# A change to a kernel

A Trainium2 kernel in raw Bass for eight cores. Each change is traced through the code before it is run; then its result is given, and at the end why.

## The inputs

From the reference program:

~~~python
D_MODEL = 1024
BATCH = 4
SEQ = 4096
DEPTH = 1
DEC_BATCH = 16
DEC_SEQ = 32
CHUNK = 64
GLA_HEADS = 4
GLA_DK = 128
GLA_DV = 256
GLA_KEY = GLA_HEADS * GLA_DK
GLA_VAL = GLA_HEADS * GLA_DV
GLA_RANK = 16
GLA_TAU = 16.0
CONV_DIM = D_MODEL
CONV_W = 3
D_FF = -(-8 * D_MODEL // (3 * 256)) * 256
N_MOD = 6
EPS = 1e-6
IN_SIZES = (GLA_KEY, GLA_KEY, GLA_VAL, GLA_VAL, GLA_RANK, CONV_DIM, CONV_DIM, CONV_DIM, D_MODEL, D_MODEL)
IN_DIM = sum(IN_SIZES)
def setup_inputs(seed: int = 0) -> dict:
    key = jax.random.key(seed)
    ks = jax.random.split(key, 24)
    f32 = jnp.float32
    D = D_MODEL
    def nrm(k, shape, scale):
        return jax.random.normal(k, shape, f32) * scale
    return {
        'x_prompt': nrm(ks[0], (BATCH, SEQ, D), 1.0),
        'x_sample': nrm(ks[1], (DEC_BATCH, DEC_SEQ, D), 1.0),
        'c_prompt': nrm(ks[2], (BATCH, D), 1.0),
        'c_sample': nrm(ks[3], (DEC_BATCH, D), 1.0),
        'state_gla': nrm(ks[4], (DEPTH, DEC_BATCH, GLA_HEADS, GLA_DK, GLA_DV), 0.5),
        'cache_conv': nrm(ks[5], (DEPTH, DEC_BATCH, CONV_W - 1, CONV_DIM), 1.0),
        'w_mod': nrm(ks[6], (DEPTH, D, N_MOD * D), 0.5 * D ** -0.5),
        'b_mod': nrm(ks[7], (DEPTH, N_MOD * D), 0.02),
        'norm1_g': 1.0 + nrm(ks[8], (DEPTH, D), 0.02),
        'w_in': nrm(ks[9], (DEPTH, D, IN_DIM), D ** -0.5),
        'w_alpha': nrm(ks[10], (DEPTH, GLA_RANK, GLA_KEY), GLA_RANK ** -0.5),
        'b_alpha': nrm(ks[11], (DEPTH, GLA_KEY), 0.02),
        'gla_norm_g': 1.0 + nrm(ks[12], (DEPTH, GLA_DV), 0.02),
        'w_gla_out': nrm(ks[13], (DEPTH, GLA_VAL, D), GLA_VAL ** -0.5),
        'conv_w': nrm(ks[14], (DEPTH, CONV_W, CONV_DIM), CONV_W ** -0.5),
        'conv_b': nrm(ks[15], (DEPTH, CONV_DIM), 0.02),
        'w_conv_out': nrm(ks[16], (DEPTH, CONV_DIM, D), CONV_DIM ** -0.5),
        'w_o': nrm(ks[17], (DEPTH, D, D), D ** -0.5),
        'norm2_g': 1.0 + nrm(ks[18], (DEPTH, D), 0.02),
        'w_ffn_in': nrm(ks[19], (DEPTH, D, 2 * D_FF), D ** -0.5),
        'w_ffn_out': nrm(ks[20], (DEPTH, D_FF, D), D_FF ** -0.5),
        'norm_f_g': 1.0 + nrm(ks[21], (D,), 0.02),
    }
~~~

## The kernel

This version passes the check below. Parts that the changes do not touch are left out, as marked.

~~~python
# ... lines 1 to 3 stand in the diff
import concourse.mybir as mybir
from concourse.bass_utils import run_bass_kernel_spmd
F32 = mybir.dt.float32
BF16 = mybir.dt.bfloat16
AF = mybir.ActivationFunctionType
ALU = mybir.AluOpType
AX = mybir.AxisListType
D = 1024
KT = 8
IN_DIM = 8208
DFF = 2816
NH = 4
EPS = 1e-6
O_Q, O_K, O_V, O_G, O_A, O_CB, O_CC, O_CH, O_GA, O_GB = 0, 512, 1024, 2048, 3072, 3088, 4112, 5136, 6160, 7184
# ... lines 18 to 21 left out
TM = 2112
TX = 2114
GRP = [(0, 512), (512, 384), (896, 384), (1280, 384), (1664, 448)]
NG = 5
GTILES = [[0, 1, 2, 3], [4, 5, 6], [7, 8, 9], [10, 11, 12], [13, 14, 15, 16]]
TGRP = [g for g in range(NG) for _ in GTILES[g]]
NPB = 4
FM_PARTS = [("q", 4), ("k", 4), ("cb", 8), ("cc", 8), ("ch", 8), ("ga", 8), ("gb", 8), ("go", 8), ("co", 8), ("f1", 44), ("md", 32)]
FM_OFF = {}
_o = 0
for _n, _c in FM_PARTS:
    FM_OFF[_n] = _o
    _o += _c
N_FM = _o
class Reg:
    __slots__ = ("name", "lw", "rd", "ov")
    def __init__(self, name):
        self.name = name
        self.lw = None
        self.rd = []
        self.ov = []
def overlap(a, b):
    a.ov.append(b)
    b.ov.append(a)
class Op:
    __slots__ = ("eng", "fn", "deps", "signal", "count", "dma", "dsem", "dval", "idx", "tag", "pos")
# ... lines 48 to 53 left out
        self.dma = dma
        self.dsem = None
        self.dval = 0
class Prog:
# ... lines 58 to 64 left out
    def op(self, eng, fn, reads=(), writes=(), dma=False, pe_acc=False):
# ... lines 66 to 116 left out
    def emit(self, nc, es, final_wait_eng="sp"):
        sems = {e: es.enter_context(nc.semaphore("s_" + e)) for e in self.ENGS}
        dsems = {e: [es.enter_context(nc.semaphore("d_%s%d" % (e, i))) for i in range(self.NDMA[e])]
# ... lines 120 to 164 left out
def build():
# ... lines 166 to 172 left out
    xp = din("xp", (NPB * 512, D))
# ... lines 174 to 178 left out
    wfm_d = din("wfm", (N_FM, 128, KT * 128))
    wa_d = din("wa", (128, KT * 16))
    w_mod = din("w_mod", (D, 6 * D))
    w_in = din("w_in", (D, IN_DIM))
    w_alpha = din("w_alpha", (16, 512))
# ... lines 184 to 195 left out
    cp_o = dout("cp", (2, D))
    ss_o = dout("ss", (2, NH, 128, 256))
    cs_o = dout("cs", (4, D))
    es = ExitStack()
    with es:
        def sb(name, shape, dt=F32):
            return es.enter_context(nc.sbuf_tensor("sb_" + name, list(shape), dt))
        NW = 13
        wring = sb("wring", (128, NW, 1024), BF16)
        wregs = [Reg("w%d" % i) for i in range(NW)]
        held = set()
        wctr = [0]
        A0 = 0
        C0 = KT * TX * 2
        B0 = 17 * 4096
        D0 = B0 + KT * TM * 2
# ... lines 212 to 215 left out
        def view(off, nbytes, dt=BF16):
            v = arena[:, off // 2:(off + nbytes) // 2]
            return v if dt == BF16 else v.bitcast(F32)
        def mreg(name, ranges, grp_):
            r = Reg(name)
            regions.append((r, ranges, grp_))
            return r
# ... lines 223 to 226 left out
        hT = view(A0, KT * TX * 2).rearrange("p (k t) -> p k t", k=KT)
        r_hT = fm_regs("hT", A0, KT, TX, GRP, "hT")
        r_hTh = mreg("hTh", [(A0 + (k * TX + TM) * 2, A0 + (k * TX + TX) * 2) for k in range(KT)], "hT")
# ... lines 230 to 246 left out
        actT = view(D0, 11 * TM * 2).rearrange("p (k t) -> p k t", k=11)
        r_act = fm_regs("act", D0, 11, TM, GRP, "act")
        def ring(name, off, nbytes, n, grp_, dt=BF16):
            vs, rs = [], []
            for i in range(n):
                vs.append(view(off + i * nbytes, nbytes, dt))
# ... lines 253 to 272 stand in the diff
            kdP.append(view(o_, 4096).rearrange("p (h t) -> p h t", h=NH))
            r_kdP.append([mreg("kdP%d_%d" % (i, h), [(o_ + h * 1024, o_ + (h + 1) * 1024)], "pre") for h in range(NH)])
        bcP, r_bcP = [], []
        for i in range(2):
# ... lines 277 to 283 stand in the diff
        bcM, r_bcM = ring("bcM", D0, TM * 4, 2, "gate", F32)
        aT = view(D0 + 40960, TM * 2)
        r_aT = [mreg("aT%d" % i, [(D0 + 40960 + c0 * 2, D0 + 40960 + (c0 + n) * 2)], "gate") for i, (c0, n) in enumerate([(i * 512, 512) for i in range(4)] + [(TP, 64)])]
        gsg, r_gsg = ring("gsg", D0, 2048, 17, "gsg")
        gB1 = view(D0 + 34816, 8192, F32).rearrange("p (a d) -> p a d", a=2)
        r_gB1 = [mreg("gB1_%d" % i, [(D0 + 34816 + i * 4096, D0 + 34816 + (i + 1) * 4096)], "gB1") for i in range(2)]
# ... lines 290 to 297 stand in the diff
        vtm, r_vtm = ring("vtm", U0 + 4096, 2048, 2, "gla")
        ojunk = view(U0 + 14336, 2048)
        r_ojunk = [mreg("ojunk%d" % h, [(U0 + 14336 + h * 512, U0 + 14336 + (h + 1) * 512)], "gla") for h in range(NH)]
        grow = view(U0, 8192, F32).rearrange("p (a d) -> p a d", a=2)
        r_grow = [mreg("grow%d" % i, [(U0 + i * 4096, U0 + (i + 1) * 4096)], "grow") for i in range(2)]
        ubr, r_ubr = ring("ubr", U0 + 8192, 2056, 2, "conv", F32)
        NU4 = 2 + GRP[4][1] - 64 + 34 * 2
# ... lines 305 to 310 stand in the diff
        r_gB2 = [mreg("gB2_%d" % i, [(U0 + 8192 + i * 4096, U0 + 8192 + (i + 1) * 4096)], "late") for i in range(2)]
        for ia in range(len(regions)):
            ra, rga, ga_ = regions[ia]
            for ib in range(ia + 1, len(regions)):
                rb, rgb, gb_ = regions[ib]
                if ga_ != gb_ and any(l1 < h2 and l2 < h1 for (l1, h1) in rga for (l2, h2) in rgb):
                    overlap(ra, rb)
        wa = sb("wa", (128, KT, 16), BF16); r_wa = Reg("wa")
        walpha = sb("walpha", (16, 512), BF16); r_walpha = Reg("walpha")
# ... lines 320 to 327 left out
        cTf = sb("cTf", (128, KT, 3)); r_cTf = Reg("cTf")
        cTb = sb("cTb", (128, KT, 3), BF16); r_cTb = Reg("cTb")
        modT = sb("modT", (128, 4, KT, 3)); r_modT = [Reg("modT%d" % i) for i in range(4)]
        consts = sb("consts", (128, 4)); r_consts = Reg("consts")
        onesb = sb("onesb", (128, 1), BF16); r_onesb = Reg("onesb")
        nbal = sb("nbal", (128, 4)); r_nbal = Reg("nbal")
# ... lines 334 to 340 stand in the diff
        rstdo = sb("rstdo", (128, 2, 4)); r_rstdo = [Reg("rstdo%d" % i) for i in range(2)]
        prevS = sb("prevS", (128, KT, 4)); r_prevS = Reg("prevS")
        ulastS = sb("ulastS", (128, KT, 4)); r_ulastS = Reg("ulastS")
        ulastP = sb("ulastP", (128, KT, 2)); r_ulastP = Reg("ulastP")
        aTp = sb("aTp", (16, 2, 512), BF16); r_aTp = [Reg("aTp%d" % i) for i in range(2)]
        NT4 = 4
        tmpB = sb("tmpB", (128, NT4, 512)); r_tmpB = [Reg("tmpB%d" % i) for i in range(NT4)]
        psum = es.enter_context(nc.psum_tensor("psum", [128, 8, 512], F32))
        r_ps = [Reg("ps%d" % i) for i in range(8)]
        ps_ctr = [0]
        def newbank():
            i = ps_ctr[0] % 8
            ps_ctr[0] += 1
            return i
# ... lines 355 to 360 left out
        def psf(b):
            return psum[:, b, :]
        def psf2(b):
            return psum[:, b:b + 2, :].rearrange("p a b -> p (a b)")
        def psb(b):
            return psum[:, b, :].bitcast(BF16)
        sel = sb("sel", (3, 2, 128)); r_sel = Reg("sel")
        ctr = {}
        def rot(name, n):
            i = ctr.get(name, 0) % n
            ctr[name] = ctr.get(name, 0) + 1
            return i
        def dma(eng, out, in_, reads, writes):
            return P.op(eng, lambda e: e.dma_start(out=out, in_=in_), reads=reads, writes=writes, dma=True)
        def act(out, in_, func, reads, writes, bias=None, scale=None, accum_out=None):
            kw = {}
            if bias is not None:
                kw["bias"] = bias
            if scale is not None:
                kw["scale"] = scale
            if accum_out is not None:
                kw["accum_out"] = accum_out
            return P.op("act", lambda e: e.activation(out=out, in_=in_, func=func, **kw), reads=reads, writes=writes)
        def tt(out, in0, in1, op, reads, writes, eng="dve"):
            return P.op(eng, lambda e: e.tensor_tensor(out=out, in0=in0, in1=in1, op=op), reads=reads, writes=writes)
        def ts(out, in0, s1, s2, op0, op1, reads, writes, eng="dve"):
            if s2 is None:
                return P.op(eng, lambda e: e.tensor_scalar(out=out, in0=in0, scalar1=s1, scalar2=None, op0=op0), reads=reads, writes=writes)
            return P.op(eng, lambda e: e.tensor_scalar(out=out, in0=in0, scalar1=s1, scalar2=s2, op0=op0, op1=op1), reads=reads, writes=writes)
        def stt(out, in0, scalar, in1, op0, op1, reads, writes, eng="dve"):
            return P.op(eng, lambda e: e.scalar_tensor_tensor(out=out, in0=in0, scalar=scalar, in1=in1, op0=op0, op1=op1), reads=reads, writes=writes)
        def cp(out, in_, reads, writes, eng="dve"):
            return P.op(eng, lambda e: e.tensor_copy(out=out, in_=in_), reads=reads, writes=writes)
        def mm(out, lhsT, rhs, start, stop, reads, writes):
            return P.op("pe", lambda e: e.matmul(out, lhsT=lhsT, rhs=rhs, start=start, stop=stop), reads=reads, writes=writes)
        def tr(out, in_, ident, reads, writes):
            return P.op("pe", lambda e: e.transpose(out=out, in_=in_, identity=ident), reads=reads, writes=writes)
        class W:
# ... lines 399 to 401 left out
            def lhs(self, k):
                return wring[:, self.s, k * 128:(k + 1) * 128]
            def row(self, c0, n):
                return wring[:, self.s, c0:c0 + n]
        def wslot():
            while True:
                s = wctr[0] % NW
# ... lines 409 to 417 stand in the diff
            dma("pool", wring[:, s, :], src, reads=[], writes=[wregs[s]])
            return W(s)
        def run(g):
            for _ in g:
                pass
        def interleave(*gens):
# ... lines 424 to 430 left out
        def merge(gens):
            lists = [g for g in gens if g is not None]
            while lists:
                for g in list(lists):
                    try:
                        next(g)
                    except StopIteration:
                        lists.remove(g)
        def spread(gens):
            todo = [[g, n, 0] for g, n in gens]
            while todo:
                e = min(todo, key=lambda x: (x[2] + 0.5) / x[1])
                try:
                    next(e[0])
                    e[2] += 1
                except StopIteration:
                    todo.remove(e)
        def chain(*gens):
            for g in gens:
                yield from g
# ... lines 451 to 460 left out
        cp(cTb[:], cTf[:], [r_cTf], [r_cTb])
        ts(nbal[:], vecs[:, V_BAL:V_BAL + 4], -1.0, None, ALU.mult, None, [r_vecs], [r_nbal])
        cp(identb[:], identf[:], [r_identf], [r_identb])
        def setup_late():
            dma("sp", rmask[:], rmask_d[:, :], [], [r_rmask])
            dma("sp", maskT[:], maskT_d[:, :], [], [r_maskT])
# ... lines 467 to 474 stand in the diff
                    u = wfm("md", pi * 8 + kk)
                    b = bank()
                    for k in range(KT):
# ... lines 478 to 483 stand in the diff
                    for s_ in range(3):
                        stt(modT[:, mi, :, s_], modT[:, mi, :, s_], 1.0, vecs[:, voff:voff + 8], ALU.add, ALU.mult,
                            [r_modT[mi], r_vecs], [r_modT[mi]])
        def mod_tm_gen():
            cp(sel[0:3, 0, :], identf[0:3, 0:1].broadcast_to([3, 128]), [r_identf], [r_sel])
            cp(sel[0:3, 1, 0:32], identf[0:3, 1:2].broadcast_to([3, 32]), [r_identf], [r_sel])
            cp(sel[0:3, 1, 32:64], identf[0:3, 2:3].broadcast_to([3, 32]), [r_identf], [r_sel])
            for six, gB, r_gB, bo in ((2, gB1, r_gB1, 0), (5, gB2, r_gB2, D)):
                dma("sp", grow[0:3, 1, :], bcp_d[0:3, bo:bo + D], [], [r_grow[1]])
                for k in range(KT):
                    u = wrow(w_mod[k * 128:(k + 1) * 128, six * D:(six + 1) * D])
                    for hf in range(2):
                        mm(psf(6 + hf)[0:3, :], cTb[:, k, :], u.row(hf * 512, 512), k == 0, k == KT - 1, [r_cTb, u.reg], [r_ps[6 + hf]])
                    yield
                for hf in range(2):
                    tt(grow[0:3, 0, hf * 512:(hf + 1) * 512], psf(6 + hf)[0:3, :], grow[0:3, 1, hf * 512:(hf + 1) * 512], ALU.add, [r_ps[6 + hf], r_grow[1]], [r_grow[0]])
                yield
                for ty in range(2):
                    R = 128 if ty == 0 else 64
                    for hf in range(2):
                        b = 6 + hf
# ... lines 505 to 510 stand in the diff
            n = len(tiles)
# ... lines 512 to 519 stand in the diff
            yield
            for j, (xi, xo, R) in enumerate(srcs):
                act(xnP[xo][0:R, :], xin[xi][0:R, :], AF.Square, [r_xin[xi]], [r_xnP[xo], r_ssq[gi]], accum_out=ssq[0:R, gi * 4 + j:gi * 4 + j + 1])
                yield
            act(rstd[:, c0:c1], ssq[:, c0:c1], AF.Ln, [r_ssq[gi], r_consts], [r_rstd[gi]], scale=1.0 / D, bias=consts[:, 0:1])
            act(rstd[:, c0:c1], rstd[:, c0:c1], AF.Exp, [r_rstd[gi]], [r_rstd[gi]], scale=-0.5)
# ... lines 526 to 530 left out
        def norm_b(i, dst, dregs, col0):
# ... lines 532 to 534 left out
            for kp in range(4):
# ... lines 536 to 543 left out
                for kk in range(2):
                    k = kp * 2 + kk
                    runs = [(0, np_, 0)]
                    if ns:
                        runs += [(np_, 32, 1), (np_ + 32, 32, 2)]
                    for (c, n, seq) in runs:
# ... lines 550 to 556 stand in the diff
                yield
        def norm_t(i):
            if i < NPB:
                return norm_b(i, hTp[i % 3], r_hTp[i % 3], 0)
            g = i - NPB
# ... lines 562 to 568 stand in the diff
            st = pb % 2
            b = newbank()
            for k in range(KT):
                mm(psf(b)[0:16, :], wa[:, k, :], hTp[pb % 3][:, k, :], k == 0, k == KT - 1, [r_wa, r_hTp[pb % 3][k]], [r_ps[b]])
            cp(aTp[:, st, :], psf(b)[0:16, :], [r_ps[b]], [r_aTp[st]])
            yield
            for h in range(NH):
                ti = rot("tmpB", NT4)
                b = newbank()
                mm(psf(b), walpha[:, h * 128:(h + 1) * 128], aTp[:, st, :], True, True, [r_walpha, r_aTp[st]], [r_ps[b]])
                act(tmpB[:, ti, :], psf(b), AF.Exp, [r_ps[b], r_nbal], [r_tmpB[ti]], scale=-1.0, bias=nbal[:, h:h + 1])
                act(tmpB[:, ti, :], tmpB[:, ti, :], AF.Ln, [r_tmpB[ti], r_consts], [r_tmpB[ti]], bias=consts[:, 1:2])
                P.op("dve", lambda e, h=h, ti=ti: e.tensor_tensor_scan(out=bcP[st][:, h, :], data0=consts[:, 1:2].broadcast_to([128, 512]), data1=tmpB[:, ti, :],
# ... lines 582 to 589 stand in the diff
            for h in range(NH):
                b = newbank()
                for k in range(KT):
                    mm(psf(b), wk[h].lhs(k), hTp[pb % 3][:, k, :], k == 0, k == KT - 1, [wk[h].reg, r_hTp[pb % 3][k]], [r_ps[b]])
                ti = rot("tmpB", NT4)
# ... lines 595 to 636 stand in the diff
                    tr(psb(b)[:, k * 128:(k + 1) * 128], Gbf[h][:, k * 128:(k + 1) * 128], identb[:, :], [r_Gbf[h], r_identb], [r_ps[b]])
                tt(GT[:, :, h * 128:(h + 1) * 128], psb(b).rearrange("p (k d) -> p k d", k=KT), modT[:, 1, :, 0:1].broadcast_to([128, KT, 128]), ALU.mult,
                   [r_ps[b], r_modT[1]], [r_GT])
                yield
            b = newbank()
            ti = rot("tmpB", NT4)
# ... lines 643 to 658 left out
        def gate_a():
            for gi_, (c0, n) in enumerate(GRP):
                b = newbank()
                for k in range(KT):
                    mm(psf(b)[0:16, 0:n], wa[:, k, :], hT[:, k, c0:c0 + n], k == 0, k == KT - 1, [r_wa, r_hT[k][gi_]], [r_ps[b]])
                rg = [r_aT[i] for i, (a0, an) in enumerate(GG) if a0 < c0 + n and c0 < a0 + an]
                cp(aT[0:16, c0:c0 + n], psf(b)[0:16, 0:n], [r_ps[b]], rg)
                yield
        def gate_h(h):
            bi = h % 2
            for i, (c0, n) in enumerate(GG):
                ti = rot("tmpB", NT4)
                b = newbank()
                mm(psf(b)[:, 0:n], walpha[:, h * 128:(h + 1) * 128], aT[0:16, c0:c0 + n], True, True, [r_walpha, r_aT[i]], [r_ps[b]])
                act(tmpB[:, ti, 0:n], psf(b)[:, 0:n], AF.Exp, [r_ps[b], r_nbal], [r_tmpB[ti]], scale=-1.0, bias=nbal[:, h:h + 1])
                act(tmpB[:, ti, 0:n], tmpB[:, ti, 0:n], AF.Ln, [r_tmpB[ti], r_consts], [r_tmpB[ti]], bias=consts[:, 1:2])
                m0 = 0 if n == 512 else 512
                P.op("dve", lambda e, c0=c0, n=n, m0=m0, ti=ti: e.tensor_tensor_scan(out=bcM[bi][:, c0:c0 + n], data0=rmask[:, m0:m0 + n], data1=tmpB[:, ti, 0:n],
                                                                                     initial=0.0, op0=ALU.mult, op1=ALU.add),
                     reads=[r_rmask, r_tmpB[ti]], writes=[r_bcM[bi]])
                yield
            act(eb[:, h, 0:16], bcM[bi][:, 127:TP:128], AF.Exp, [r_bcM[bi]], [r_eb[h]], scale=-1.0 / 16)
            act(eb[:, h, 16:18], bcM[bi][:, TP + 31:TM:32], AF.Exp, [r_bcM[bi]], [r_eb[h]], scale=-1.0 / 16)
        def qk_h(h, wq, wk):
            bi = h % 2
            for w_, OUT, r_OUT, is_q in ((wq, qdT, r_qd, True), (wk, kdT, r_kd, False)):
                for gi_, (c0, n) in enumerate(GRP):
# ... lines 686 to 688 left out
                    ti = rot("tmpB", NT4)
# ... lines 690 to 697 left out
        def g_gen(wg):
            for t in range(17):
                c0, R = tile_cols(t)
                g_ = TGRP[t]
                for hf in range(2):
# ... lines 703 to 705 left out
                    ti = rot("tmpB", NT4)
# ... lines 707 to 711 left out
        def mbank():
            return [2, 3, 6, 7][rot("mbank", 4)]
        def gla_V(t, wv, hf):
            c0, R = tile_cols(t)
            g_ = TGRP[t]
            if hf == 0:
                gst[t]["vi"] = rot("vtm", 2)
            vi = gst[t]["vi"]
# ... lines 720 to 729 stand in the diff
            gst[t] = {"si": si}
            bA, bB = 4, 5
            for h in range(NH):
                mm(psf(bA)[0:R, h * R:(h + 1) * R], kdT[:, h, c0:c0 + R], qdT[:, h, c0:c0 + R], True, True, [r_kd[h][t], r_qd[h][t]], [r_ps[bA]])
            for h in range(NH):
                tr(psb(bB)[0:R, h * 128:(h + 1) * 128], kdT[:, h, c0:c0 + R], identb[:, :], [r_kd[h][t], r_identb], [r_ps[bB]])
            mk, r_mk = (maskT, r_maskT) if R == 128 else (maskS, r_maskS)
# ... lines 737 to 749 stand in the diff
            gst[t]["ob"] = [0, 1]
            for h in range(NH):
                bo = gst[t]["ob"][h // 2]
                ob = psf(bo)[:, (h % 2) * 256:(h % 2 + 1) * 256]
                mm(ob[0:R, :], sTm[si][0:R, h * R:(h + 1) * R], vtm[vi][0:R, h * 256:(h + 1) * 256], True, False, [r_sTm[si], r_vtm[vi]], [r_ps[bo]])
                if t < NPT:
                    mm(ob[0:R, :], qdT[:, h, c0:c0 + R], Sbf[:, h, :], False, True, [r_qd[h][t], r_Sbf[h]], [r_ps[bo]])
                else:
                    for s in range(2):
                        mm(ob[32 * s:32 * s + 32, :], qdT[:, h, c0 + 32 * s:c0 + 32 * s + 32], Sbfs[:, s, h, :], False, True,
                           [r_qd[h][t], r_Sbfs[s]], [r_ps[bo]])
        def gla_U(t):
            for h in range(NH):
                pv = psf(4 + h // 2)[:, (h % 2) * 256:(h % 2 + 1) * 256]
                if t == 0:
# ... lines 765 to 775 stand in the diff
            so = rot("so", 2)
            gst[t]["so"] = so
            for h in range(NH):
                if t < NPT - 1:
                    act(Sbf[:, h, :], S32[:, h, :], AF.Copy, [r_S32[h], r_eb[h]], [r_Sbf[h]], scale=eb[:, h, t:t + 1])
# ... lines 781 to 803 left out
        def gla_gen(wv):
# ... lines 805 to 808 left out
            for step in range(n + 3):
# ... lines 810 to 815 left out
                if a is not None:
                    gla_V(a, wv, 0)
                    yield
                    gla_V(a, wv, 1)
                    yield
                if b is not None:
# ... lines 822 to 829 stand in the diff
                        gla_U(b)
                    if d is not None:
                        gla_C(d)
                    yield
                    yield from gla_N(b)
# ... lines 835 to 839 left out
        def conv_gen(bank):
            n4 = GRP[4][1] - 64
            Us = ub4[:, 2 + n4:NU4].rearrange("p (s t) -> p s t", s=2)
            for c in range(KT):
# ... lines 844 to 897 left out
                for g in range(4):
                    cu(g)
                    cx, r_cx = taps(g)
                    yield
                    cv(g, cx, r_cx)
                    if g == 3:
                        cx, r_cx = taps(4)
# ... lines 905 to 919 stand in the diff
                for g, (c0, n) in enumerate(GRP):
                    prev = None
                    for i in range(2):
                        wg_, wy = ws[2 * i], ws[2 * i + 1]
                        bg = bank()
                        for k in range(KT):
                            mm(psf(bg)[:, 0:n], wg_.lhs(k), hT[:, k, c0:c0 + n], k == 0, k == KT - 1, [wg_.reg, r_hT[k][g]], [r_ps[bg]])
                        ti = rot("tmpB", NT4)
# ... lines 928 to 944 left out
        def wo_gen(wo, filler):
            xv = [xnb_[0], xnb_[1]] + [tmpB[:, i, :].bitcast(BF16) for i in range(2)]
            xg = [r_xnb[0], r_xnb[1], r_tmpB[0], r_tmpB[1]]
            st = {}
# ... lines 949 to 960 left out
            def stats(t):
# ... lines 962 to 964 left out
                xi = rot("xnb4", 4)
# ... lines 966 to 969 left out
            def scale(t):
                R = tile_cols(t)[1]
                xi, gi = st[t]
                ts(xv[xi][0:R, :], xres[0:R, t, :], rstd[0:R, gi * 4:gi * 4 + 1], None, ALU.mult, None, r_xres[t] + [r_rstd[gi]], [xg[xi]])
            def post(t):
                c0, R = tile_cols(t)
                g_ = TGRP[t]
                xi, gi = st[t]
                for (k0, nk, on_act) in ((0, 4, True), (4, 2, True), (6, 2, False)):
# ... lines 979 to 982 left out
                    for kk in range(nk):
                        k = k0 + kk
                        for (co, nn, seq) in ([(0, 128, 0)] if R == 128 else [(0, 32, 1), (32, 32, 2)]):
                            o_ = h2T[:, k, c0 + co:c0 + co + nn]
# ... lines 987 to 1004 left out
        def ffn1_gen(part):
            for j in range(11):
                jj = part * 11 + j
                w1, w2 = wfm("f1", jj), wfm("f1", 22 + jj)
                for g, (c0, n) in enumerate(GRP):
# ... lines 1010 to 1012 left out
                    ti = rot("tmpB", NT4)
# ... lines 1014 to 1019 left out
        def ffn2_gen(part):
# ... lines 1021 to 1026 left out
            st = {}
# ... lines 1028 to 1032 left out
            for t in range(17):
# ... lines 1034 to 1046 left out
                if part == 1:
                    gi = rot("ssq", 4)
                    sc = gi * 4
                    st[t] = gi
                    xi = rot("xnb", 2)
                    act(xnb_[xi][0:R, :], xres[0:R, t, :], AF.Square, r_xres[t], [r_xnb[xi], r_ssq[gi]], accum_out=ssq[0:R, sc:sc + 1])
                    act(rstd[0:R, sc:sc + 1], ssq[0:R, sc:sc + 1], AF.Ln, [r_ssq[gi], r_consts], [r_rstd[gi]], scale=1.0 / D, bias=consts[0:R, 0:1])
                    act(rstd[0:R, sc:sc + 1], rstd[0:R, sc:sc + 1], AF.Exp, [r_rstd[gi]], [r_rstd[gi]], scale=-0.5)
                yield
# ... lines 1056 to 1097 stand in the diff
            else:
                interleave(qk_h(h, wq[h], wk[h]), pre_final_a())
            if h + 2 < NH:
                wq.append(wfm("q", h + 2))
# ... lines 1102 to 1128 stand in the diff
        wo = [wrow(w_o[k * 128:(k + 1) * 128, :]) for k in range(KT)]
        f1 = ffn1_gen(0)
        run(wo_gen(wo, f1))
        run(f1)
        run(ffn2_gen(0))
        run(ffn1_gen(1))
# ... lines 1135 to 1142 left out
def prepare_inputs(ncores, x_prompt, x_sample, c_prompt, c_sample, state_gla, cache_conv, w_mod, b_mod, norm1_g,
# ... lines 1144 to 1170 left out
    parts = []
# ... lines 1172 to 1183 left out
    wfm = np.ascontiguousarray(np.concatenate(parts, axis=0))
    wa = np.ascontiguousarray(wi[:, O_A:O_A + 16].reshape(KT, 128, 16).transpose(1, 0, 2).reshape(128, KT * 16))
# ... lines 1186 to 1188 left out
    for c in range(ncores):
        sq, hf = c // 2, c % 2
# ... lines 1191 to 1214 left out
        sq, hf = c // 2, c % 2
# ... lines 1216 to 1232 left out
~~~

## The check

Each version is built for the chip and then run in the instruction-level simulator with its race detector on. The run must end, and the outputs must be finite and agree with the reference within bounds. A version can fail by a data race, a semaphore race, a deadlock, NaN or inf, wrong values, a read of memory that it has not written, or a refusal by the build. The simulator fills memory that was never written with NaN and refuses most reads of bytes that still belong to an earlier tile.

## Change 1, to the kernel above

~~~diff
--- before.py
+++ after.py
@@ -1,3 +1,4 @@
+import itertools
 import numpy as np
 from contextlib import ExitStack
 import concourse.bass as bass
@@ -253,20 +254,17 @@
                 rs.append(mreg("%s%d" % (name, i), [(off + i * nbytes, off + (i + 1) * nbytes)], grp_))
             return vs, rs
         xnP, r_xnP = ring("xnP", B0, 2048, 16, "pre")
-        for o_, n_ in ((C0, 3), (C0 + 30720, 1)):
+        for o_, n_ in ((C0, 3), (C0 + 30720, 2), (D0 + 16384, 2), (D0 + 37888, 4)):
             xa, xb = ring("xnQ%d" % o_, o_, 2048, n_, "pre")
             xnP, r_xnP = xnP + xa, r_xnP + xb
-        NXN = 20
         hTp, r_hTp = [], []
-        for i in range(3):
-            o_ = D0 + 21504 + i * 8192
-            hTp.append(view(o_, 8192).rearrange("p (k t) -> p k t", k=KT))
-            r_hTp.append([mreg("hTp%d_%d" % (i, k), [(o_ + k * 1024, o_ + (k + 1) * 1024)], "pre") for k in range(KT)])
+        for c_ in (1536, 512, 1024):
+            hTp.append(hT[:, :, c_:c_ + 512])
+            r_hTp.append([mreg("hTp%d_%d" % (c_, k), [(A0 + (k * TX + c_) * 2, A0 + (k * TX + c_ + 512) * 2)], "pre") for k in range(KT)])
         S32 = view(D0 + 34816, 4096, F32).rearrange("p (h v) -> p h v", h=NH)
         r_S32 = [mreg("S32_%d" % h, [(D0 + 34816 + h * 1024, D0 + 34816 + (h + 1) * 1024)], "gla") for h in range(NH)]
         Sbf = view(D0 + 38912, 2048).rearrange("p (h v) -> p h v", h=NH)
         r_Sbf = [mreg("Sbf_%d" % h, [(D0 + 38912 + h * 512, D0 + 38912 + (h + 1) * 512)], "gla") for h in range(NH)]
-        G32, r_G32 = ring("G32", C0 + 6144, 4096, NH, "pre", F32)
         kdP, r_kdP = [], []
         for i in range(2):
             o_ = C0 + 22528 + i * 4096
@@ -277,7 +275,7 @@
             o_ = D0 + i * 8192
             bcP.append(view(o_, 8192, F32).rearrange("p (h t) -> p h t", h=NH))
             r_bcP.append([mreg("bcP%d_%d" % (i, h), [(o_ + h * 2048, o_ + (h + 1) * 2048)], "pre") for h in range(NH)])
-        kdtmP, r_kdtmP = ring("kdtmP", D0 + 16384, 1024, 5, "pre")
+        kdtmP, r_kdtmP = ring("kdtmP", C0 + 6144, 1024, 16, "pre")
         GT = view(C0 + 6144, 8192).rearrange("p (k d) -> p k d", k=KT)
         r_GT = mreg("GT", [(C0 + 6144, C0 + 6144 + 8192)], "fin")
         Gbf, r_Gbf = ring("Gbf", C0 + 22528, 2048, NH, "fin")
@@ -290,8 +288,6 @@
         Sbfs = view(C0 + 17408, 4096).rearrange("p (s h v) -> p s h v", s=2, h=NH)
         r_Sbfs = [mreg("Sbfs%d" % s, [(C0 + 17408 + s * 2048, C0 + 17408 + (s + 1) * 2048)], "gla") for s in range(2)]
         s0s, r_s0s = ring("s0s", C0 + 21504, 4096, 2, "gla", F32)
-        Xs = view(C0 + 29696, 4096, F32)
-        r_X = mreg("X", [(C0 + 29696, C0 + 33792)], "gla")
         sTm, r_sTm = ring("sTm", D0 + 40960, 1024, 2, "gla")
         kdtm, r_kdtm = ring("kdtm", D0 + 43008, 1024, 2, "gla")
         ogb, r_ogb = ring("ogb", U0, 2048, 2, "gla")
@@ -305,6 +301,13 @@
         ub4 = view(U0 + 12304, NU4 * 4, F32)
         r_ub4 = mreg("ub4", [(U0 + 12304, U0 + 12304 + NU4 * 4)], "conv")
         xin, r_xin = ring("xin", U0, 4096, 4, "xin", F32)
+        xin2, r_xin2 = ring("xinB", D0 + 21504, 4096, 4, "xin", F32)
+        xin, r_xin = xin + xin2, r_xin + r_xin2
+        for s_ in (9, 11, 0):
+            xin.append(wring[:, s_:s_ + 2, :].rearrange("p a b -> p (a b)").bitcast(F32))
+            r_xin.append(Reg("xinW%d" % s_))
+            overlap(r_xin[-1], wregs[s_])
+            overlap(r_xin[-1], wregs[s_ + 1])
         xnb_, r_xnb = ring("xnb", U0, 2048, 2, "late")
         tmpA, r_tmpA = ring("tmpA", U0 + 4096, 2048, 2, "late", F32)
         gB2 = view(U0 + 8192, 8192, F32).rearrange("p (a d) -> p a d", a=2)
@@ -334,7 +337,6 @@
         ssq = sb("ssq", (128, 16)); r_ssq = [Reg("ssq%d" % i) for i in range(4)]
         rstd = sb("rstd", (128, 16)); r_rstd = [Reg("rstd%d" % i) for i in range(4)]
         nbP = sb("nbP", (128, 2, 4)); r_nbP = [Reg("nbP%d" % i) for i in range(2)]
-        deP = sb("deP", (128, 2, 4)); r_deP = [Reg("deP%d" % i) for i in range(2)]
         ksum = sb("ksum", (128, 4)); r_ksum = Reg("ksum")
         eb = sb("eb", (128, NH, 18)); r_eb = [Reg("eb%d" % h) for h in range(NH)]
         ssqo = sb("ssqo", (128, 2, 4)); r_ssqo = [Reg("ssqo%d" % i) for i in range(2)]
@@ -409,9 +411,9 @@
                 wctr[0] += 1
                 if s not in held:
                     return s
-        def wfm(part, i):
+        def wfm(part, i, after=()):
             s = wslot()
-            dma("pool", wring[:, s, :], wfm_d[FM_OFF[part] + i], reads=[], writes=[wregs[s]])
+            dma("pool", wring[:, s, :], wfm_d[FM_OFF[part] + i], reads=after, writes=[wregs[s]])
             return W(s)
         def wrow(src):
             s = wslot()
@@ -467,8 +469,7 @@
             dma("sp", maskS[:], maskS_d[:, :], [], [r_maskS])
             dma("sp", flag[:], flag_d[:, :], [], [r_flag])
             dma("sp", gn[:], gn_d[:, :], [], [r_gn])
-            dma("pool", wa[:], wa_d.rearrange("p (k c) -> p k c", c=16), [], [r_wa])
-            dma("pool", walpha[:], w_alpha[:, :], [], [r_walpha])
+        mdregs = []
         def mod_fm_gen(parts, bank=newbank):
             for (pi, six, mi) in parts:
                 for kk in range(8):
@@ -478,6 +479,7 @@
                         mm(psf(b)[:, 0:3], u.lhs(k), cTb[:, k, :], k == 0, k == KT - 1, [u.reg, r_cTb], [r_ps[b]])
                     col = V_BMOD + six * 8 + kk
                     ts(modT[:, mi, kk, :], psf(b)[:, 0:3], vecs[:, col:col + 1], None, ALU.add, None, [r_ps[b], r_vecs], [r_modT[mi]])
+                    mdregs.append(u.reg)
                     yield
                 if mi in (1, 3):
                     voff = V_N1 if mi == 1 else V_N2
@@ -505,6 +507,7 @@
                         mm(psf(b)[0:R, :], sel[0:3, ty, 0:R], grow[0:3, 0, hf * 512:(hf + 1) * 512], True, True, [r_sel, r_grow[0]], [r_ps[b]])
                         act(gB[0:R, ty, hf * 512:(hf + 1) * 512], psf(b)[0:R, :], AF.Copy, [r_ps[b]], [r_gB[ty]])
                     yield
+        xlast = [0]
         def norm_a(i, after=[]):
             tiles = blk_tiles(i)
             gi = rot("ssq", 4)
@@ -512,8 +515,9 @@
             c0, c1 = gi * 4, gi * 4 + n
             srcs = []
             for j, (src, R) in enumerate(tiles):
-                xi = rot("xin", 4)
-                xo = rot("xnP", NXN)
+                xi = 8 + j if i == NPB + NG - 2 else rot("xin", 8)
+                xlast[0] = xi
+                xo = rot("xnP", 16) if i < NPB else 16 + rot("xnM", 11)
                 dma("sp", xin[xi][0:R, :], src, after, [r_xin[xi]])
                 srcs.append((xi, xo, R))
             xts[i] = [(xo, R) for (_, xo, R) in srcs]
@@ -550,7 +554,7 @@
                         o_ = dst[:, k, col0 + c:col0 + c + n]
                         i_ = psb(b)[:, kk * 512 + c:kk * 512 + c + n]
                         rr = [r_ps[b], r_modT[1], r_modT[0]]
-                        if kp % 2 == 0:
+                        if k in (0, 2, 5):
                             act(o_, i_, AF.Identity, rr, [dregs[k]], scale=modT[:, 1, k, seq:seq + 1], bias=modT[:, 0, k, seq:seq + 1])
                         else:
                             ts(o_, i_, modT[:, 1, k, seq:seq + 1], modT[:, 0, k, seq:seq + 1], ALU.mult, ALU.add, rr, [dregs[k]])
@@ -562,7 +566,7 @@
             return norm_b(i, hT, [r_hT[k][g] for k in range(KT)], GRP[g][0])
         def blk_tiles(i):
             if i < NPB:
-                return [(xp[(i * 4 + j) * 128:(i * 4 + j + 1) * 128, :], 128) for j in range(4)]
+                return [(xp[((NPB - 1 - i) * 4 + j) * 128:((NPB - 1 - i) * 4 + j + 1) * 128, :], 128) for j in range(4)]
             return [(xm[t * 128:(t + 1) * 128, :], 128) if t < NPT else (xs[:, :], 64) for t in GTILES[i - NPB]]
         xts = {}
         def pre_gate(pb):
@@ -582,8 +586,10 @@
                                                                         initial=0.0, op0=ALU.mult, op1=ALU.add),
                      reads=[r_consts, r_tmpB[ti]], writes=[r_bcP[st][h]])
                 yield
-            ts(nbP[:, st, :], bcP[st][:, :, 511], -1.0 / 16, None, ALU.mult, None, r_bcP[st], [r_nbP[st]])
-            act(deP[:, st, :], nbP[:, st, :], AF.Exp, [r_nbP[st]], [r_deP[st]])
+            if pb == 0:
+                ts(nbP[:, st, :], bcP[st][:, :, 511], -1.0 / 16, None, ALU.mult, None, r_bcP[st], [r_nbP[st]])
+            else:
+                stt(nbP[:, st, :], bcP[st][:, :, 511], -1.0 / 16, nbP[:, 1 - st, :], ALU.mult, ALU.add, r_bcP[st] + [r_nbP[1 - st]], [r_nbP[st]])
             yield
         def pre_keys(pb, wk):
             st = pb % 2
@@ -595,42 +601,35 @@
                 act(tmpB[:, ti, :], bcP[st][:, h, :], AF.Exp, [r_bcP[st][h], r_nbP[st]], [r_tmpB[ti]], scale=1.0 / 16, bias=nbP[:, st, h:h + 1])
                 tt(kdP[st][:, h, :], psf(b), tmpB[:, ti, :], ALU.mult, [r_ps[b], r_tmpB[ti]], [r_kdP[st][h]])
                 yield
-        def pre_state(pb):
+        def pre_ktm(pb):
             st = pb % 2
-            kts = []
             for t in range(4):
-                ki = rot("kdtmP", 5)
-                kts.append(ki)
+                ki = pb * 4 + t
                 b = newbank()
                 for h in range(NH):
                     tr(psb(b)[:, h * 128:(h + 1) * 128], kdP[st][:, h, t * 128:(t + 1) * 128], identb[:, :], [r_kdP[st][h], r_identb], [r_ps[b]])
-                act(kdtmP[ki], psb(b)[:, 0:512], AF.Copy, [r_ps[b]], [r_kdtmP[ki]])
-                if t % 2 == 1:
-                    yield
-            bk = newbank()
-            for h in range(NH):
-                for t in range(4):
-                    mm(psf(bk)[:, h:h + 1], kdtmP[kts[t]][:, h * 128:(h + 1) * 128], onesb[:, :], t == 0, t == 3, [r_kdtmP[kts[t]], r_onesb], [r_ps[bk]])
-            if pb == 0:
-                cp(ksum[:], psf(bk)[:, 0:4], [r_ps[bk]], [r_ksum])
-            else:
-                tt(ksum[:], ksum[:], deP[:, st, :], ALU.mult, [r_ksum, r_deP[st]], [r_ksum])
-                tt(ksum[:], psf(bk)[:, 0:4], ksum[:], ALU.add, [r_ps[bk], r_ksum], [r_ksum])
+                cp(kdtmP[ki], psb(b)[:, 0:512], [r_ps[b]], [r_kdtmP[ki]])
+                yield
+        def pre_state():
+            NT = NPB * 4
+            xs_ = [xts[j // 4][j % 4][0] for j in range(NT)]
             for h in range(NH):
                 b = newpair()
                 for hf in range(2):
-                    for t in range(4):
-                        xo = xts[pb][t][0]
-                        mm(psf(b + hf), kdtmP[kts[t]][:, h * 128:(h + 1) * 128], xnP[xo][:, hf * 512:(hf + 1) * 512], t == 0, t == 3,
-                           [r_kdtmP[kts[t]], r_xnP[xo]], [r_ps[b + hf]])
-                if pb == 0:
-                    cp(G32[h], psf2(b), [r_ps[b], r_ps[b + 1]], [r_G32[h]])
-                else:
-                    stt(G32[h], G32[h], deP[:, st, h:h + 1], psf2(b), ALU.mult, ALU.add, [r_G32[h], r_deP[st], r_ps[b], r_ps[b + 1]], [r_G32[h]])
-                yield
+                    for j in range(NT):
+                        mm(psf(b + hf), kdtmP[j][:, h * 128:(h + 1) * 128], xnP[xs_[j]][:, hf * 512:(hf + 1) * 512], j == 0, j == NT - 1,
+                           [r_kdtmP[j], r_xnP[xs_[j]]], [r_ps[b + hf]])
+                        if j % 8 == 7:
+                            yield
+                    (act(Gbf[h][:, hf * 512:(hf + 1) * 512], psf(b + hf), AF.Copy, [r_ps[b + hf]], [r_Gbf[h]]) if hf else
+                     cp(Gbf[h][:, hf * 512:(hf + 1) * 512], psf(b + hf), [r_ps[b + hf]], [r_Gbf[h]]))
+            b = newbank()
+            for h in range(NH):
+                for j in range(NT):
+                    mm(psf(b)[:, h:h + 1], kdtmP[j][:, h * 128:(h + 1) * 128], onesb[:, :], j == 0, j == NT - 1, [r_kdtmP[j], r_onesb], [r_ps[b]])
+            cp(ksum[:], psf(b)[:, 0:4], [r_ps[b]], [r_ksum])
+            yield
         def pre_final_a():
-            for h in range(NH):
-                act(Gbf[h], G32[h], AF.Copy, [r_G32[h]], [r_Gbf[h]])
             for h in range(NH):
                 b = newbank()
                 for k in range(KT):
@@ -720,10 +719,7 @@
             b = mbank()
             for k in range(KT):
                 mm(psf(b)[0:R, :], hT[:, k, c0:c0 + R], wv[k].row(hf * 512, 512), k == 0, k == KT - 1, [r_hT[k][g_], wv[k].reg], [r_ps[b]])
-            if hf == 0:
-                act(vtm[vi][0:R, 0:512], psf(b)[0:R, :], AF.Copy, [r_ps[b]], [r_vtm[vi]])
-            else:
-                cp(vtm[vi][0:R, 512:1024], psf(b)[0:R, :], [r_ps[b]], [r_vtm[vi]])
+            act(vtm[vi][0:R, hf * 512:(hf + 1) * 512], psf(b)[0:R, :], AF.Copy, [r_ps[b]], [r_vtm[vi]])
         def gla_A(t):
             c0, R = tile_cols(t)
             si = rot("sm", 2)
@@ -737,13 +733,13 @@
             tt(sTm[si][0:R, 0:NH * R].rearrange("p (h i) -> p h i", h=NH), psf(bA)[0:R, 0:NH * R].rearrange("p (h i) -> p h i", h=NH),
                mk[0:R, 0:R].unsqueeze(1).broadcast_to([R, NH, R]), ALU.mult, [r_ps[bA], r_mk], [r_sTm[si]])
             act(kdtm[si][0:R, :], psb(bB)[0:R, 0:512], AF.Copy, [r_ps[bB]], [r_kdtm[si]])
-        def gla_S(t, s):
+        def gla_S(t, s, bks=(4, 5)):
             R = tile_cols(t)[1]
             vi, si = gst[t]["vi"], gst[t]["si"]
             p0, p1 = (0, R) if s is None else (32 * s, 32 * s + 32)
             for h in range(NH):
-                mm(psf(4 + h // 2)[:, (h % 2) * 256:(h % 2 + 1) * 256], kdtm[si][p0:p1, h * 128:(h + 1) * 128], vtm[vi][p0:p1, h * 256:(h + 1) * 256], True, True,
-                   [r_kdtm[si], r_vtm[vi]], [r_ps[4 + h // 2]])
+                mm(psf(bks[h // 2])[:, (h % 2) * 256:(h % 2 + 1) * 256], kdtm[si][p0:p1, h * 128:(h + 1) * 128], vtm[vi][p0:p1, h * 256:(h + 1) * 256], True, True,
+                   [r_kdtm[si], r_vtm[vi]], [r_ps[bks[h // 2]]])
         def gla_O(t):
             c0, R = tile_cols(t)
             vi, si = gst[t]["vi"], gst[t]["si"]
@@ -765,11 +761,10 @@
                     tt(S32[:, h, :], S32[:, h, :], pv, ALU.add, [r_S32[h], r_ps[4 + h // 2]], [r_S32[h]])
                 else:
                     stt(S32[:, h, :], S32[:, h, :], eb[:, h, t - 1:t], pv, ALU.mult, ALU.add, [r_S32[h], r_eb[h], r_ps[4 + h // 2]], [r_S32[h]])
-        def gla_X(s):
-            X3 = Xs.rearrange("p (h v) -> p h v", h=NH)
-            tt(Xs, psum[:, 4:6, :].rearrange("p a b -> p (a b)"), s0s[s], ALU.add, [r_ps[4], r_ps[5], r_s0s[s]], [r_X])
-            for h in range(NH):
-                act(s0s[s][:, h * 256:(h + 1) * 256], X3[:, h, :], AF.Copy, [r_X, r_eb[h]], [r_s0s[s]], scale=eb[:, h, 16 + s:17 + s])
+        def gla_X(s, bks):
+            for h in range(NH):
+                stt(s0s[s][:, h * 256:(h + 1) * 256], psf(bks[h // 2])[:, (h % 2) * 256:(h % 2 + 1) * 256], eb[:, h, 16 + s:17 + s], s0s[s][:, h * 256:(h + 1) * 256],
+                    ALU.mult, ALU.add, [r_ps[bks[h // 2]], r_eb[h], r_s0s[s]], [r_s0s[s]])
             dma("sp", ss_o[s].rearrange("h p v -> p h v"), s0s[s].rearrange("p (h v) -> p h v", h=NH), [r_s0s[s]], [])
         def gla_N(t):
             R = tile_cols(t)[1]
@@ -822,8 +817,9 @@
                     if b == NPT:
                         gla_O(b)
                         for s in range(2):
-                            gla_S(b, s)
-                            gla_X(s)
+                            bks = (4, 5) if s == 0 else (mbank(), mbank())
+                            gla_S(b, s, bks)
+                            gla_X(s, bks)
                     else:
                         gla_S(b, None)
                         gla_O(b)
@@ -905,15 +901,16 @@
                     yield
                 cv(4, cx, r_cx)
                 yield
-        def cache_out(src, nrow, regs_src, dst):
+        def cache_out(src, nrow, regs_src, dst, bank):
             for half in range(2):
-                b = newbank()
+                b = bank()
                 for cc_ in range(4):
                     c = half * 4 + cc_
                     tr(psf(b)[0:nrow, cc_ * 128:(cc_ + 1) * 128], src[:, c, :], identf[:, :], [regs_src, r_identf], [r_ps[b]])
                 ti = rot("tmpB", NT4)
                 cp(tmpB[0:nrow, ti, :], psf(b)[0:nrow, :], [r_ps[b]], [r_tmpB[ti]])
                 dma("sp", dst[:, half * 512:(half + 1) * 512], tmpB[0:nrow, ti, :], [r_tmpB[ti]], [])
+                yield
         def y_gen(bank):
             for c in range(KT):
                 ws = [wfm("ga", c), wfm("go", c), wfm("gb", c), wfm("co", c)]
@@ -1056,42 +1053,55 @@
             if part == 1:
                 final(16)
         run(norm_a(0))
-        setup_late()
+        dma("pool", wa[:], wa_d.rearrange("p (k c) -> p k c", c=16), [], [r_wa])
+        dma("pool", walpha[:], w_alpha[:, :], [], [r_walpha])
         run(mod_fm_gen([(0, 0, 0), (1, 1, 1)]))
         wk = []
         for h in range(NH):
             u = wfm("k", h)
             held.add(u.s)
             wk.append(u)
-        na1 = norm_a(1, [r_modT[0]])
-        next(na1)
+        NBK = NPB + NG
+        nas = [None] * NBK
+        def begin(i):
+            if i < NBK and nas[i] is None:
+                nas[i] = norm_a(i, ldafter[0])
+                next(nas[i])
+                ldafter[0] = [r_xin[xlast[0]]]
+        ldafter = [[mdregs[11]]]
+        begin(1)
+        begin(2)
         run(norm_t(0))
-        spread([(na1, 8), (pre_gate(0), 6)])
-        NBK = NPB + NG
-        for s_ in range(-1, NBK - 1):
+        cp(hT[:, :, TM:TX], hTp[0][:, :, 510:512], r_hTp[0], [r_hTh])
+        spread([(pre_gate(0), 6), (nas[1], 7)])
+        state = pre_state()
+        spread([(norm_t(1), 4), (pre_keys(0, wk), 4), (nas[2], 7)])
+        for s_ in range(0, NBK - 2):
             parts = []
+            begin(s_ + 3)
+            begin(s_ + 4)
+            parts.append((norm_t(s_ + 2), 4))
             if s_ + 3 < NBK:
-                parts.append((norm_a(s_ + 3), 8))
-            if s_ + 2 < NBK:
-                parts.append((norm_t(s_ + 2), 4))
-            if 0 <= s_ < NPB:
+                parts.append((nas[s_ + 3], 7))
+            if 0 < s_ < NPB:
                 parts.append((pre_keys(s_, wk), 4))
-            if 0 < s_ + 1 < NPB:
+            if s_ + 1 < NPB:
                 parts.append((pre_gate(s_ + 1), 6))
             if 0 <= s_ - 1 < NPB:
-                parts.append((pre_state(s_ - 1), 6))
+                parts.append((pre_ktm(s_ - 1), 4))
+            if s_ >= NPB + 1:
+                parts.append((itertools.islice(state, 5), 5))
             spread(parts)
-            if s_ == NPB - 1:
-                cp(hT[:, :, TM:TX], hTp[(NPB - 1) % 3][:, :, 510:512], r_hTp[(NPB - 1) % 3], [r_hTh])
+        setup_late()
         b = newbank()
-        ti = rot("xin", 4)
+        ti = rot("xin", 8)
         dma("sp", xin[ti][0:4, :], cc0_d[:, :], [], [r_xin[ti]])
         for c in range(KT):
             tr(psf(b)[:, c * 4:(c + 1) * 4], xin[ti][0:4, c * 128:(c + 1) * 128], identf[0:4, 0:4], [r_xin[ti], r_identf], [r_ps[b]])
         cp(prevS[:], psf(b)[:, 0:KT * 4].rearrange("p (c f) -> p c f", f=4), [r_ps[b]], [r_prevS])
-        run(gate_a())
-        run(gate_h(0))
-        wq = [wfm("q", h) for h in range(2)]
+        spread([(gate_a(), 5), (itertools.islice(state, 3), 3)])
+        spread([(gate_h(0), 5), (state, 4)])
+        wq = [wfm("q", h, [r_hT[0][1]]) for h in range(2)]
         for h in range(NH):
             if h + 1 < NH:
                 interleave(qk_h(h, wq[h], wk[h]), gate_h(h + 1))
@@ -1102,27 +1112,32 @@
         held.clear()
         for s in range(2):
             dma("sp", s0s[s].rearrange("p (h v) -> p h v", h=NH), s0_d[s].rearrange("h p v -> p h v"), [], [r_s0s[s]])
+        for s in range(2):
+            cp(Sbfs[:, s, :, :], s0s[s].rearrange("p (h v) -> p h v", h=NH), [r_s0s[s]], [r_Sbfs[s]])
+            for h in range(NH):
+                act(s0s[s][:, h * 256:(h + 1) * 256], s0s[s][:, h * 256:(h + 1) * 256], AF.Copy, [r_s0s[s], r_eb[h]], [r_s0s[s]], scale=eb[:, h, 16 + s:17 + s])
         wg = [wrow(w_in[k * 128:(k + 1) * 128, O_G:O_G + D]) for k in range(KT)]
         run(g_gen(wg))
+        conv = conv_gen(mbank)
+        next(conv)
         wv = []
         for k in range(KT):
             u = wrow(w_in[k * 128:(k + 1) * 128, O_V:O_V + D])
             held.add(u.s)
             wv.append(u)
+        next(conv)
+        next(conv)
+        next(conv)
+        next(conv)
         run(pre_final_b(wv))
-        for s in range(2):
-            cp(Sbfs[:, s, :, :], s0s[s].rearrange("p (h v) -> p h v", h=NH), [r_s0s[s]], [r_Sbfs[s]])
-        conv = conv_gen(mbank)
         gla = gla_gen(wv)
-        spread([(gla, 114), (conv, 80)])
+        spread([(gla, 114), (conv, 75)])
         held.clear()
         for h in range(NH):
             dma("sp", sp_o[h, :, :], S32[:, h, :], [r_S32[h]], [])
-        cache_out(ulastS, 4, r_ulastS, cs_o)
-        cache_out(ulastP, 2, r_ulastP, cp_o)
         def ybank():
             return rot("ybank", 6)
-        merge([y_gen(ybank), chain(mod_tm_gen(), mod_fm_gen([(2, 3, 2), (3, 4, 3)], ybank))])
+        spread([(y_gen(ybank), 80), (chain(mod_tm_gen(), cache_out(ulastS, 4, r_ulastS, cs_o, ybank), cache_out(ulastP, 2, r_ulastP, cp_o, ybank), mod_fm_gen([(2, 3, 2), (3, 4, 3)], ybank)), 46)])
         for t in range(17):
             R = 128 if t < NPT else 64
             dma("sp", xres[0:R, t, :], x_src(t), [], r_xres[t])
~~~

### Trace

1. Hunks in order.
- `import itertools`.
- `xnP` grows to 16+3+2+2+4 = 27 slots; `hTp` becomes three column windows of `hT` (1536, 512, 1024); `G32` goes.
- `kdtmP` moves to C0+6144, 16 slots.
- `Xs` goes.
- `xin` gains 4 slots at D0+21504 and 3 views on `wring` slots 9-10, 11-12, 0-1.
- `deP` goes; `wfm` gains `after`; `wa`/`walpha` loads move forward; `mdregs` collects weight regs.
- `norm_a` picks `xi` and `xo` anew; `norm_b` changes its engine split; prefix blocks are reversed.
- `pre_gate` makes `nbP` cumulative; `pre_ktm` and `pre_state` replace the state update.
- `gla_V` on ACT only; `gla_S`/`gla_X` take banks; `cache_out` becomes a generator on `ybank`.
- New main schedule; `setup_late()` moves later; `s0s` is prescaled; `conv` starts five steps early.

2. Layout. C0 = 8·2114·2 = 33824. Are ranges inside group "pre", which get no overlap edge, disjoint? C0 side: xnQ 0..6144, `kdtmP` 6144..22528, `kdP` 22528..30720, xnQ 30720..34816, and C0+34816 = 68640 < B0 = 69632. D0 side: `bcP` 0..16384, xnQ 16384..20480, xnQ 37888..46080; `xinB` 21504..37888 is group "xin". All disjoint. `xnM` uses slots 16..26, which is 11, as `rot("xnM", 11)` says.

3. `hTp` inside `hT`. `hTp[0]` (1536..2048) covers groups 3 and 4, `hTp[1]` (512..1024) groups 1 and 2, `hTp[2]` (1024..1536) groups 2 and 3. Group g is written by `norm_t(4+g)` at s_ = 2+g. Group 0 (0..512) at s_=2 touches none. Group 1 at s_=3 hits `hTp[1]`, last read by `pre_keys(1)` at s_=1. Group 2 at s_=4 hits `hTp[2]`, last read at s_=2. Group 3 at s_=5 hits `hTp[0]`, last read by `pre_keys(3)` at s_=3. Groups "pre" and "hT" differ, so `overlap` links them. The halo copy follows `run(norm_t(0))`, block 0 is now the latest 512 rows, and `norm_t(3)` rewrites `hTp[0]` only at s_=1. The halo columns are the right ones.

4. `xin` ring. `begin(i)` issues all DMAs at once. Slots: block 0: 0-3, 1: 4-7, 2: 0-3, 3: 4-7, 4: 0-3, 5: 4-6, 6: 7,0,1, 7: 8,9,10, 8: 2,3,4,5. Is a slot overwritten before its reader is issued? Block 3 begins at s_=0, after `nas[1]` finished; block 4 too, after `nas[2]`. Block 5 begins at s_=1, after `nas[3]` ran at s_=0. Block 6 (s_=2) follows `nas[3]` and `nas[4]`. Block 8 begins at s_=4; slots 2,3 (block 4) and 4,5 (block 5, run at s_=2) are free. Each reader precedes the next writer.

5. `xinW`. The 16 "md" loads take slots 0..12,0,1,2; `wk` holds 3..6. The views use 9..12, 0, 1, none held. Both overlaps are registered. The views are read at s_=4; `wq` then takes slots 7, 8, 9, 10, with slot 9 ordered through `overlap(r_xin[-1], wregs[s_])`. The view is 2048 bf16 = 1024 fp32 columns, the shape `xin` needs.

6. `xnM` ring: block 4: 0-3, 5: 4-6, 6: 7-9, 7: 10,0,1, 8: 2..5. Block 7 writes at s_=4, block 4 was read by `norm_t(4)` at s_=2. Block 8 writes at s_=5, block 5 was read at s_=3. The prefix keeps slots 0..15 until `pre_state`. `rot("ssq", 4)` is taken at `begin`; block i+4 writes only in `nas[i+4]`, after `nas[i]` ended, so the index does not clash.

7. Prefix arithmetic. For the key at position j, the weight must be exp(−(decay after j)/16). `nbP[st] = −bc[511]/16 + nbP[1−st]` sums this block and all later ones, since block 0 is the latest. `pre_gate(s_+1)` writes `nbP[(s_+1)%2]` while `pre_keys(s_)` reads the other half. `pre_keys(0)` runs before the loop, `pre_ktm(0)` at s_=1 reads `kdP[0]`, and `pre_keys(2)` rewrites it at s_=2. `pre_ktm(3)` ends at s_=4, before `state` starts at s_=5. `kdtmP[j]` and `xs_[j]` pair the same tokens.

8. `pre_state` holds a bank across yields. It yields at j=7 and j=15, four times a head, 17 in all. The reading copy comes only after the yield at j=15. `newpair` is left out; `newbank` is `ps_ctr[0] % 8` with no notion of a held bank. The bank is reissued if enough `newbank` calls fall before the copy. At s_=5, 6 the partner `norm_t` has 4 steps. If it takes one bank a step (its line is left out), the order is state, norm, state, norm, state, norm, state, norm, state; head 0 sees about 4 foreign banks before its last copy, below the 7 needed to reach b+1.

9. Head 2. Yields 1-5 at s_=5, 6-10 at s_=6. Head 2 takes its pair (b, b+1) at yield 9, and yield 10 stops after j=15 of hf=0, uncopied. Order at s_=6: state 6 (0.1), norm (0.125), 7 (0.3), norm (0.375), 8 (0.5), norm (0.625), 9 (0.7), norm (0.875), 10 (0.9). So one norm bank follows the pair: b+2. The `cc0` transpose takes b+3. With `gate_a` (5) and the slice (3): gate 0 at 0.1 takes b+4; state 11 (0.167) copies bank b and starts hf=1 in b+1, j 0..7; gate 1 (0.3) takes b+5; at the tie 0.5 gate 2 comes first, b+6; state 12 finishes j 8..15; gate 3 (0.7) takes b+7; state 13 (0.833) copies b+1 and takes head 3's pair. Bank b is copied before its reuse and b+1 is never reached. The margin for b+1 is one bank.

10. Head 3. Its pair (p, p+1) is open at yield 13. Gate 4 takes p+2. Then `gate_h(0)`: p+3 (0.1), state 14, p+4 (0.3), state 15 copies p, p+5 (0.5), state 16, p+6 (0.7), state 17 copies p+1, takes p+7 for `ksum` and copies it. The last gate chunk takes p, already copied. `gate_h` work after its last yield still runs, as `spread` goes to StopIteration.

11. Arena conflicts during `state`. `aT` at D0+40960 overlays xnQ slots 24..26, read last by `norm_t(7)` at s_=5. `bcM` overlays `bcP` and slots 21-22, both finished. `Gbf` (C0+22528..30720) overlays `kdP`, finished at s_=4. The homes of `qdT`/`kdT` are left out; `qk_h` is issued after `state` ends.

12. `setup_late()` precedes `gate_h(0)`, the printed reader of `rmask`. `Sbfs` and `s0s` (C0+17408..29696) overlay `Gbf` and `kdtmP` but not `GT` (6144..14336). `pre_final_a` has read `Gbf` before. `Sbfs` is copied before the scale by `eb`, on `r_s0s`. `gla_X` gives pv·eb + s0·eb, the old product, with one PSUM input. For s=1, `mbank()` twice gives two distinct banks with no yield before `gla_X`; whether `conv` holds one across a yield is left out.

13. Early `conv`: its weights take unheld slots, and five steps stay within chunk 0 (ten steps a chunk), well before the ring wraps. `cache_out` on `ybank` writes and copies its bank within one step; the ring has 6 banks.

14. No fault is found that the printed lines make certain. The riskiest new access is bank b+1 of head 2, open across yields 11-13; the copy `act(Gbf[h][:, hf * 512:...], psf(b + hf), ...)` is issued before `newbank` wraps to it. Unseen alignment in `newpair` and the `mbank` sharing with `conv` remain open. The forecast is a pass.

Verdict before the run: it passes the check (chance of passing: 66 in 100).

### Result

The version failed with a data race.

~~~text
PsumBankConflict: PSUM bank conflict (core 0): DVE READ(psum) and the earlier Activation READ(psum) both use PSUM bank 0, partitions 0-31, and nothing orders them: the earlier instruction is Activation instruction #7 and engine DVE is only synchronized with Activation instructions through #6.
Prior Instruction I-8900 : ACT Activation out=[dt.bfloat16@sb_arena_set+1536:[[83136, 128], [1, 512]]] in=[dt.bfloat16@psum_set:[[8192, 128], [1, 512]], dt.float32@sb_modT_set:[[96, 128], [1, 1]], dt.float32@sb_modT_set+24:[[96, 128], [1, 1]], 0] func=ActivationFunctionType.Identity  update:S[s_act]++1
Current Instruction I-11215 : DVE TensorScalarPtr out=[dt.bfloat16@sb_arena_set+3650:[[83136, 128], [1, 512]]] in=[dt.bfloat16@psum_set+512:[[8192, 128], [1, 512]], dt.float32@sb_modT_set+27:[[96, 128], [1, 1]], dt.float32@sb_modT_set+3:[[96, 128], [1, 1]]] op0=AluOpType.mult reverse0=False op1=AluOpType.add reverse1=False apply_transpose=False is_tensor_scalar_addr=False is_scalar_tensor_tensor=False is_tensor_tensor_scan=False negate_second_output=False  update:S[s_dve]++1
~~~

## Trying a fix

The message names two reads of PSUM bank 0 in partitions 0-31: an Activation read starting at `psum_set` and a DVE read at `psum_set+512`. The `modT` offsets, 0 and 24 against 3 and 27, make them k=0 and k=1 of `norm_b`. Both come from `psb(b)`, a bank of 1024 bf16 elements, with `kk*512` as the offset. The changed test `k in (0, 2, 5)` sends k=0 to ACT and k=1 to DVE. Two readers of `r_ps[b]` put no dependency on each other, and the Trainium skill's PSUM page counts read against read as a collision. Pairs 2/3 and 4/5 split likewise. With no order between the two readers, both halves of a bank need one engine. Choosing by `kp` supplies that without serialising engines; `kp == 0` keeps the shift towards DVE. `pre_state` copies `b` and `b+1`, separate banks.

~~~diff
--- before.py
+++ after.py
@@ -555,5 +555,5 @@
                         i_ = psb(b)[:, kk * 512 + c:kk * 512 + c + n]
                         rr = [r_ps[b], r_modT[1], r_modT[0]]
-                        if k in (0, 2, 5):
+                        if kp == 0:
                             act(o_, i_, AF.Identity, rr, [dregs[k]], scale=modT[:, 1, k, seq:seq + 1], bias=modT[:, 0, k, seq:seq + 1])
                         else:
~~~

Each bank of `norm_b` now has one reading engine: ACT for `kp` 0, DVE for the other three. Arithmetic and bank counts stay as they were, so no space total moves. The failure came in the first prefix block, so the later schedule is untested: the left-out `newpair`, the banks held by `pre_state`, and the five early `conv` steps before `pre_final_b` could each hide a second fault. A pass is somewhat likelier than not. Chance of passing: 69 in 100.

The patched version passed the check.

The run confirms that one reading engine a bank in `norm_b` is enough for the check; the patched version was not run on a chip. The patch cures the fault without added waits, but ACT now takes two of eight k slices, not the change's three. Listing `r_ps[b]` among the writes would keep three, at the cost of an order.

## Why change 1 failed

The rule comes from the Trainium skill, "PSUM — Partial Sum Buffer": two engines on one bank and quadrant at once collide, reads against reads included, even at disjoint columns. Before the change `kp % 2 == 0` kept both readers of a bank on one engine. On a chip an overlap raises `PSUM_COLLISION` and readers mostly get wrong data, so the harm is real (not run there).

The trace in hindsight. Step 1 noted that "`norm_b` changes its engine split", and no later step returned to it. The printed `k = kp * 2 + kk`, together with `psb(b)` sliced by `kk * 512`, was enough to check which engine reads which bank.

Steps 8 to 10 tested banks only for reissue by `newbank`, never for two reading engines. Step 14, "No fault is found that the printed lines make certain", is false, and the riskiest access it named was the wrong one. The open banks in `pre_state` also stand in the patched version, which passed.

Step 8's bound of 7 for b+1 is one low: after the pair, b is reached at the 7th call and b+1 at the 8th. Step 11's "slots 21-22" is one too many: `bcM` ends at D0 + 2·2112·4 = D0+16896, so it overlays slot 21 (from D0+16384) and not slot 22 (from D0+18432). Neither slip bears on the failure.

To carry over. When a change reassigns PSUM evacuations between ACT and DVE, list every engine that reads or writes each bank. Two engines on one bank and quadrant need an ordering, reads against reads and disjoint columns included, so without one the engine choice has to follow the bank index and not the slice index.
